# A change to a kernel

A Trainium2 kernel in Tile. Each change is traced through the code before it is run; then its result is given, and at the end why.

## The inputs

From the reference program:

~~~python
D_MODEL = 2048
BATCH = 1
SEQ = 256
DEPTH = 1
CHUNK = 64
HG_HEADS = 8
HG_DK = 128
HG_DV = 128
HG_WIDTH = HG_HEADS * HG_DV
AT_HEADS = 16
AT_DH = 64
AT_WIDTH = AT_HEADS * AT_DH
LEFT_CHUNKS = 8
BAND = (LEFT_CHUNKS + 1) * CHUNK
REL_CLIP = 256
N_REL = 2 * REL_CLIP + 1
D_FF = 4 * D_MODEL
N_BRANCH = 2
EPS = 1e-6
D_IN = 4 * HG_WIDTH + 3 * AT_WIDTH + N_BRANCH * D_MODEL
SPLIT_POINTS = (HG_WIDTH, 2 * HG_WIDTH, 3 * HG_WIDTH, 4 * HG_WIDTH,
                4 * HG_WIDTH + AT_WIDTH, 4 * HG_WIDTH + 2 * AT_WIDTH, 4 * HG_WIDTH + 3 * AT_WIDTH)
kernel_name = "hybrid_hgrn2_chunkattn_gated_block"
_drawn_inputs = setup_inputs
def setup_inputs(seed: int = 0) -> dict:
    key = jax.random.key(seed)
    ks = jax.random.split(key, 13)
    f32 = jnp.float32
    x = jax.random.normal(ks[0], (BATCH, SEQ, D_MODEL), f32)
    w_in = jax.random.normal(ks[1], (DEPTH, D_MODEL, D_IN), f32) * D_MODEL ** -0.5
    lb_logits = jax.random.normal(ks[2], (DEPTH + 1, HG_WIDTH), f32)
    hg_norm_w = 1.0 + 0.02 * jax.random.normal(ks[3], (DEPTH, HG_DV), f32)
    rel_bias = 0.1 * jax.random.normal(ks[4], (DEPTH, AT_HEADS, N_REL), f32)
    w_branch_a = jax.random.normal(ks[5], (DEPTH, HG_WIDTH, D_MODEL), f32) * HG_WIDTH ** -0.5
    w_branch_b = jax.random.normal(ks[6], (DEPTH, AT_WIDTH, D_MODEL), f32) * AT_WIDTH ** -0.5
    w_out = jax.random.normal(ks[7], (DEPTH, D_MODEL, D_MODEL), f32) * D_MODEL ** -0.5
    norm_mix_w = 1.0 + 0.02 * jax.random.normal(ks[8], (DEPTH, D_MODEL), f32)
    norm_mlp_w = 1.0 + 0.02 * jax.random.normal(ks[9], (DEPTH, D_MODEL), f32)
    w_up = jax.random.normal(ks[10], (DEPTH, D_MODEL, D_FF), f32) * D_MODEL ** -0.5
    w_down = jax.random.normal(ks[11], (DEPTH, D_FF, D_MODEL), f32) * D_FF ** -0.5
    norm_final_w = 1.0 + 0.02 * jax.random.normal(ks[12], (D_MODEL,), f32)
    return {"x": x, "w_in": w_in, "lb_logits": lb_logits, "hg_norm_w": hg_norm_w,
            "rel_bias": rel_bias, "w_branch_a": w_branch_a, "w_branch_b": w_branch_b,
            "w_out": w_out, "norm_mix_w": norm_mix_w, "norm_mlp_w": norm_mlp_w,
            "w_up": w_up, "w_down": w_down, "norm_final_w": norm_final_w}
def setup_inputs(seed=0):
    import zlib
    import numpy as np
    out = dict(_drawn_inputs(seed))
    spreads = {}
    factors = {'hg_norm_w': 21.624,
     'rel_bias': 44.645,
     'norm_mix_w': 5.431,
     'norm_mlp_w': 14.59,
     'norm_final_w': 24.835}
    for name, (base, spread) in spreads.items():
        noise = np.random.default_rng([zlib.crc32(name.encode()), seed]).standard_normal(out[name].shape)
        drawn = base * np.exp(spread * noise) if base else spread * noise
        out[name] = __import__('jax').numpy.asarray(drawn.astype(out[name].dtype))
    for name, factor in factors.items():
        out[name] = (out[name] * factor).astype(out[name].dtype)
    return out
~~~

## The kernel

This version passes the check below. Lines that stand in the diff are not repeated here, as marked.

~~~python
from contextlib import ExitStack
import concourse.bass as bass
import concourse.tile as tile
from concourse import mybir
from concourse._compat import with_exitstack
from concourse.masks import make_identity
F32 = mybir.dt.float32
F32R = mybir.dt.float32r
I32 = mybir.dt.int32
AF = mybir.ActivationFunctionType
ALU = mybir.AluOpType
AX = mybir.AxisListType
PSUM = bass.MemoryType.PSUM
P = 128
T = 256
NM = T // P
D = 2048
KD = D // P
FF = 8192
NC = 512
CH = 64
EPS = 1e-6
HG = 1024
DK = 128
NH = 4
NEG = -1e30
LN_MIN = 2.0 ** -64
C_HQ, C_HF, C_HI, C_HG = 0, HG, 2 * HG, 3 * HG
C_AQ, C_AK, C_AV = 4 * HG, 5 * HG, 6 * HG
C_GA, C_GB = 7 * HG, 7 * HG + D
def bc(ap, pos, n):
    dims = [list(d) for d in ap.ap]
    dims.insert(pos, [0, n])
    return bass.AP(tensor=ap.tensor, offset=ap.offset, ap=dims)
def rev(ap):
    (p, n), (step, size) = ap.ap
    return bass.AP(tensor=ap.tensor, offset=ap.offset + (size - 1) * step, ap=[[p, n], [-step, size]])
@with_exitstack
# ... lines 39 to 46 stand in the diff
    w_in, w_branch_a, w_branch_b = w_in[0], w_branch_a[0], w_branch_b[0]
# ... lines 48 to 62 stand in the diff
    nc.gpsimd.memset(ones, 1.0)
    mhalf = const.tile([P, 4], F32, name="mhalf")
    nc.gpsimd.memset(mhalf, -0.5)
    def split(hi, lo, src):
        nc.scalar.copy(hi, src)
        nc.vector.tensor_tensor(lo, src, hi.bitcast(F32), op=ALU.subtract)
    def rsqrt(dst, ssq, n, width):
# ... lines 70 to 137 stand in the diff
    lm = const.tile([P, 8], F32, name="lm")
    e01 = const.tile([P, 2, 8], F32, name="e01")
    nc.vector.tensor_tensor(lm, l0, l1, op=ALU.max)
    nc.vector.tensor_tensor(e01[:, 0, :], l0, lm, op=ALU.subtract)
    nc.vector.tensor_tensor(e01[:, 1, :], l1, lm, op=ALU.subtract)
    nc.scalar.activation(e01, e01, AF.Exp)
    nc.vector.tensor_tensor(lm, e01[:, 0, :], e01[:, 1, :], op=ALU.add)
    nc.vector.reciprocal(lm, lm)
    nc.vector.tensor_tensor(lb, e01[:, 0, :], lm, op=ALU.mult)
    nc.vector.tensor_scalar(omlb, lb, -1.0, 1.0, op0=ALU.mult, op1=ALU.add)
    LEVELS = (1, 2, 4, 8, 16, 32)
    masks = const.tile([P, len(LEVELS), 64], F32, name="masks")
    nc.gpsimd.memset(masks, 1.0)
    for i, B in enumerate(LEVELS):
        v = masks[:, i, :].rearrange("p (n b) -> p n b", b=B)
        nc.gpsimd.affine_select(v, v, pattern=[[-2 * B, 64 // B], [0, B]], compare_op=ALU.is_ge,
# ... lines 154 to 160 stand in the diff
    nc.scalar.dma_start(hgw, bass.AP(tensor=hg_norm_w.tensor, offset=hg_norm_w.offset, ap=[[0, P], [1, DK]]))
# ... lines 162 to 220 stand in the diff
            npair = 2 * T // (2 * B)
            v = lambda a: a.rearrange("p h t -> p (h t)").rearrange("p (n u b) -> p n u b", u=2, b=B)
            bv, kv, qv = v(b), v(kk), v(q)
            ref = bc(bv[:, :, 0, B - 1], 2, B)
            e = hp.tile([P, npair, 2, B], F32, name=f"e{n}_{B}", tag="e", bufs=2)
            kl = kls[i % 2]
            klv = v(kl)
            nc.vector.tensor_tensor(e[:, :, 1, :], bv[:, :, 1, :], ref, op=ALU.subtract)
            if B > 1:
                nc.vector.tensor_tensor(e[:, :, 0, :], ref, bv[:, :, 0, :], op=ALU.subtract)
                nc.scalar.activation(e, e, AF.Exp)
                nc.vector.tensor_tensor(klv[:, :, 0, :], kv[:, :, 0, :], e[:, :, 0, :], op=ALU.mult)
            else:
                nc.scalar.activation(e[:, :, 1, :], e[:, :, 1, :], AF.Exp)
                nc.vector.tensor_copy(klv[:, :, 0, :], kv[:, :, 0, :])
            qr = hp.tile([P, npair, B], F32, name=f"qr{n}_{B}", tag="qr", bufs=2)
            nc.vector.tensor_tensor(qr, qv[:, :, 1, :], e[:, :, 1, :], op=ALU.mult)
            qf = qr.rearrange("p n b -> p (n b)")
            ps = ps_sm.tile([P, 2, NM, 64], F32, name=f"ps{n}_{B}", tag="sm")
            for h in range(2):
                for m in range(NM):
                    nc.tensor.matmul(ps[:, h, m, :], kl[:, h, m * P:(m + 1) * P],
                                     qf[:, (2 * h + m) * 64:(2 * h + m + 1) * 64], start=True, stop=True)
            dst = sd.rearrange("p h m t -> p (h m) t").rearrange("p a (n u b) -> p a n u b", u=2, b=B)[:, :, :, 1, :]
            src = ps.rearrange("p h m t -> p (h m) t").rearrange("p a (n b) -> p a n b", b=B)
            mask = bc(masks[:, i, :].rearrange("p (n b) -> p n b", b=B).bitcast(I32), 1, 2 * NM)
            nc.vector.copy_predicated(dst, mask, src)
        e1 = hp.tile([P, 2, T], F32, name=f"e1{n}", tag="e", bufs=2)
        nc.scalar.activation(e1, b, AF.Exp)
        e2 = hp.tile([P, 2, 4, CH], F32, name=f"e2{n}", tag="e", bufs=2)
        bch = b.rearrange("p h (c t) -> p (h c) t", t=CH)
        nc.vector.tensor_tensor(e2.rearrange("p h c t -> p (h c) t"), bc(bch[:, :, CH - 1], 2, CH), bch, op=ALU.subtract)
        nc.scalar.activation(e2, e2, AF.Exp)
        ql = hp.tile([P, 2, T], F32, name=f"ql{n}", tag="ql", bufs=1)
        nc.vector.tensor_tensor(ql[:, :, CH:], q[:, :, CH:], e1[:, :, CH:], op=ALU.mult)
        kc = hp.tile([P, 2, T], F32, name=f"kc{n}", tag="kc", bufs=1)
        nc.vector.tensor_tensor(kc, kk, e2.rearrange("p h c t -> p h (c t)"), op=ALU.mult)
        ps = ps_sm.tile([P, 2, NM, 64], F32, name=f"ps{n}_64", tag="sm")
        for h in range(2):
            for m in range(NM):
                nc.tensor.matmul(ps[:, h, m, :], kc[:, h, m * P:(m + 1) * P],
                                 ql[:, h, m * P + CH:(m + 1) * P], start=True, stop=True)
        nc.vector.tensor_copy(sd[0:CH, :, :, CH:], ps[0:CH])
        for h in range(2):
            nc.vector.tensor_scalar(kc[:, h, 0:CH], kc[:, h, 0:CH], e1[:, h, 2 * CH - 1:2 * CH], None, op0=ALU.mult)
            nc.vector.tensor_scalar(ql[:, h, 3 * CH:], ql[:, h, 3 * CH:], e1[:, h, 3 * CH - 1:3 * CH], None, op0=ALU.mult)
        ps = ps_sm.tile([P, 2, P], F32, name=f"ps{n}_128", tag="sm")
        for h in range(2):
            nc.tensor.matmul(ps[:, h, :], kc[:, h, 0:P], ql[:, h, P:T], start=True, stop=True)
        so = hp.tile([P, 2, P], F32, name=f"so{n}", tag="so", bufs=2)
        nc.scalar.copy(so, ps)
        qk = hp.tile([P, 2, T], F32, name=f"qk{n}", tag="e", bufs=2)
        nc.vector.tensor_tensor(qk, q, kk, op=ALU.mult)
        psd = ps_sm.tile([P, 2, NM], F32, name=f"psd{n}", tag="sm")
        for h in range(2):
            for m in range(NM):
                nc.tensor.matmul(psd[:, h, m:m + 1], qk[:, h, m * P:(m + 1) * P], ones, start=True, stop=True)
        dg = small.tile([P, 2, NM], F32, name=f"dg{n}", tag="dg")
        nc.vector.tensor_copy(dg, psd)
        return sd, so, dg
    ya = []
# ... lines 282 to 288 stand in the diff
                c = slice((h0 + h) * DK, (h0 + h + 1) * DK)
                if m:
                    nc.tensor.matmul(po[:, h, :], so[:, h, :], vs[0][:, c], start=True, stop=False)
                nc.tensor.matmul(po[:, h, :], sd[:, h, m, :], vs[m][:, c], start=m == 0, stop=True)
            o = hp.tile([P, 2, DK], F32, name=f"o{n}{m}", tag="o", bufs=3)
            for h in range(2):
                c = slice((h0 + h) * DK, (h0 + h + 1) * DK)
                nc.vector.scalar_tensor_tensor(o[:, h, :], vs[m][:, c], dg[:, h, m:m + 1], po[:, h, :],
                                               op0=ALU.mult, op1=ALU.add)
            sq = hp.tile([P, 2, DK], F32, name=f"osq{n}{m}", tag="o", bufs=3)
            s2 = small.tile([P, 2], F32, name=f"os{n}{m}", tag="os")
            nc.scalar.activation(sq, o, AF.Square)
            nc.vector.tensor_reduce(s2, sq, axis=AX.X, op=ALU.add)
            ro = small.tile([P, 2], F32, name=f"ro{n}{m}", tag="ro")
            rsqrt(ro, s2, DK, 2)
            for h in range(2):
                c = slice((h0 + h) * DK, (h0 + h + 1) * DK)
                nc.vector.scalar_tensor_tensor(o[:, h, :], o[:, h, :], ro[:, h:h + 1], gws[m][:, c],
                                               op0=ALU.mult, op1=ALU.mult)
            tp = ps_tp.tile([P, 2, P], F32, name=f"tpo{n}{m}", tag="tp")
# ... lines 309 to 340 stand in the diff
        bias = bp.tile([P, T], F32, name=f"bias{hd}", tag="bias", bufs=3)
        rb = rel_bias[hd]
# ... lines 343 to 350 stand in the diff
        mx = small.tile([P, 2], F32, name=f"mx{hd}", tag="mx")
        nc.vector.tensor_reduce(mx[:, 0:1], s[:, 0:P], axis=AX.X, op=ALU.max, negate=True)
        nc.vector.tensor_reduce(mx[:, 1:2], s[:, P:], axis=AX.X, op=ALU.max, negate=True)
        sums = small.tile([P, 2], F32, name=f"sum{hd}", tag="sums")
        nc.scalar.activation(s[:, 0:P], s[:, 0:P], AF.Exp, bias=mx[:, 0:1], accum_out=sums[:, 0:1])
        nc.scalar.activation(s[:, P:], s[:, P:], AF.Exp, bias=mx[:, 1:2], accum_out=sums[:, 1:2])
        rs = small.tile([P, 2], F32, name=f"rs{hd}", tag="rs")
        nc.vector.reciprocal(rs, sums)
        tp = ps_tp.tile([P, 3, P], F32, name=f"tpp{hd}", tag="tp")
        for i in range(3):
            nc.tensor.transpose(tp[:, i, :], s[:, i * P:(i + 1) * P], ident)
        pt = bp.tile([P, 3, P], F32, name=f"pt{hd}", tag="pt", bufs=2)
# ... lines 363 to 369 stand in the diff
            c = slice(P * pr + 64 * j, P * pr + 64 * j + 64)
            nc.tensor.matmul(po[:, 0, j, :], pt[:, 0, :], vs[0][:, c], start=True, stop=True)
            nc.tensor.matmul(po[:, 1, j, :], pt[:, 1, :], vs[0][:, c], start=True, stop=False)
            nc.tensor.matmul(po[:, 1, j, :], pt[:, 2, :], vs[1][:, c], start=False, stop=True)
        o = bp.tile([P, NM, 2, 64], F32, name=f"oa{g}{pr}", tag="oa", bufs=2)
        for j, (pt, rs) in enumerate(hds):
            for m in range(NM):
                nc.vector.tensor_scalar(o[:, m, j, :], po[:, m, j, :], rs[:, m:m + 1], None, op0=ALU.mult)
        tp = ps_tp.tile([P, NM, P], F32, name=f"tpa{g}{pr}", tag="tp")
        for m in range(NM):
# ... lines 380 to 419 stand in the diff
    ssq2 = small.tile([P, NM, 4], F32, name="ssq2", tag="ssq2")
    hT = []
    for n in range(4):
        for m in range(NM):
            t = mp.tile([P, NC], F32, name=f"h1_{n}_{m}", tag="h1", bufs=8)
# ... lines 425 to 485 stand in the diff
    import concourse.bacc as _bacc
    import concourse.tile as _tile
    from concourse import mybir as _mybir
# ... lines 489 to 496 stand in the diff
        dt = _mybir.dt.from_np(_np.dtype(dtype))
        args.append(nc.dram_tensor(f"out_{i}_dram", shape, dt, kind="ExternalOutput").ap())
    with _tile.TileContext(nc) as tc:
        tile_hybrid_block(tc, *args)
    r = _run(nc, [arrays], core_ids=[0])
    got = tuple(r.results[0][f"out_{i}_dram"] for i in range(len(_OUTS)))
    return got[0]
~~~

## The check

Each version is built for the chip and then run in the instruction-level simulator with its race detector on. The run must end, and the outputs must be finite and agree with the reference within bounds. A version can fail by a data race, a semaphore race, a deadlock, NaN or inf, wrong values, a read of memory that it has not written, or a refusal by the build. The simulator fills memory that was never written with NaN and refuses most reads of bytes that still belong to an earlier tile. Tile gives a tile its slot at its first write; tiles of one tag take their slots in the order in which the code first writes them, while other ready work may be reordered; a deadlock over slots is found when the kernel is built.

## Change 1, to the kernel above

~~~diff
--- before.py
+++ after.py
@@ -39,8 +39,8 @@
 def tile_hybrid_block(
     ctx: ExitStack,
     tc: tile.TileContext,
-    x, w_in, lb_logits, hg_norm_w, rel_bias, w_branch_a, w_branch_b,
-    w_out, norm_mix_w, norm_mlp_w, w_up, w_down, norm_final_w, out,
+    x, x_t, cols, w_in, hg_norm_w, rel_bias, w_branch_a, w_branch_b,
+    w_out, w_up, w_down, norm_final_w, out,
 ):
     nc = tc.nc
     x, out = x[0], out[0]
@@ -48,15 +48,14 @@
     w_out, w_up, w_down, rel_bias = w_out[0], w_up[0], w_down[0], rel_bias[0]
     const = ctx.enter_context(tc.tile_pool(name="const", bufs=1))
     wpool = ctx.enter_context(tc.tile_pool(name="wpool", bufs=1))
-    apool = ctx.enter_context(tc.tile_pool(name="apool", bufs=16))
+    apool = ctx.enter_context(tc.tile_pool(name="apool", bufs=8))
     small = ctx.enter_context(tc.tile_pool(name="small", bufs=4))
-    ps_acc = ctx.enter_context(tc.tile_pool(name="ps_acc", bufs=4, space=PSUM))
+    ps_acc = ctx.enter_context(tc.tile_pool(name="ps_acc", bufs=2, space=PSUM))
     ps_tp = ctx.enter_context(tc.tile_pool(name="ps_tp", bufs=2, space=PSUM))
     ps_sm = ctx.enter_context(tc.tile_pool(name="ps_sm", bufs=2, space=PSUM))
-    vecs = const.tile([48, P], F32, name="vecs")
-    nc.scalar.dma_start(vecs[0:16, :], norm_mix_w[0].rearrange("(a p) -> a p", p=P))
-    nc.scalar.dma_start(vecs[16:32, :], norm_mlp_w[0].rearrange("(a p) -> a p", p=P))
-    nc.scalar.dma_start(vecs[32:48, :], lb_logits.rearrange("l (a p) -> (l a) p", p=P))
+    vt = const.tile([P, 48], F32, name="vt")
+    nc.scalar.dma_start(vt, cols)
+    wmix, wmlp = vt[:, 0:16], vt[:, 16:32]
     ident = const.tile([P, P], F32, name="ident")
     make_identity(nc, ident)
     ones = const.tile([P, 1], F32, name="ones")
@@ -70,68 +69,116 @@
         ms = small.tile([P, width], F32, name="ms", tag=f"ms{width}")
         nc.vector.tensor_scalar(ms, ssq, 1.0 / n, EPS, op0=ALU.mult, op1=ALU.add)
         nc.gpsimd.tensor_tensor(dst, ms, mhalf[:, :width], op=ALU.pow)
-    def act_tiles(what):
-        return [(apool.tile([P, 4, T], F32R, name=f"{what}h{c}", tag="act"),
-                 apool.tile([P, 4, T], F32R, name=f"{what}l{c}", tag="act"))
-                for c in range(1)][0]
+    def new_act(what):
+        return apool.tile([P, 4, 2, T], F32R, name=f"act_{what}", tag="act")
     def transpose4(src, what):
         tp = ps_tp.tile([P, 4, P], F32, name=f"tp_{what}", tag="tp")
         for j in range(4):
             nc.tensor.transpose(tp[:, j, :], src[:, j * P:(j + 1) * P], ident)
         return tp
-    def gemm(lhs, w, n0, nkt, what, ncols=NC):
-        acc = [ps_acc.tile([P, NC], F32, name=f"acc_{what}_{m}", tag="acc") for m in range(NM)]
-        for k4 in range(nkt // 4):
-            raw = wpool.tile([P, 4, NC], F32, name=f"raw_{what}_{k4}", tag="raw", bufs=3)
-            nc.sync.dma_start(
-                raw[:, :, :ncols],
-                w[k4 * 4 * P:(k4 + 1) * 4 * P, n0:n0 + ncols].rearrange("(a p) n -> p a n", p=P),
-            )
-            for k2 in range(2):
-                wh = wpool.tile([P, 2, NC], F32R, name=f"wh_{what}_{k4}_{k2}", tag="wh", bufs=4)
-                wl = wpool.tile([P, 2, NC], F32R, name=f"wl_{what}_{k4}_{k2}", tag="wl", bufs=4)
+    def weights(w, n0, nkt, ncols, what, step=None):
+        kpr = 4 * NC // ncols
+        half = kpr // 2
+        for k0 in range(0, nkt, kpr):
+            raw = wpool.tile([P, 4 * NC], F32, name=f"raw_{what}_{k0}", tag="raw", bufs=3)
+            raw = raw.rearrange("p (a n) -> p a n", n=ncols)
+            dstep = step or kpr
+            for i in range(0, kpr, dstep):
+                nc.sync.dma_start(
+                    raw[:, i:i + dstep, :],
+                    w[(k0 + i) * P:(k0 + i + dstep) * P, n0:n0 + ncols].rearrange("(a p) n -> p a n", p=P),
+                )
+            for i in range(0, kpr, half):
+                wh = wpool.tile([P, 2 * NC], F32R, name=f"wh_{what}_{k0 + i}", tag="wh", bufs=4)
+                wl = wpool.tile([P, 2 * NC], F32R, name=f"wl_{what}_{k0 + i}", tag="wl", bufs=4)
+                wh = wh.rearrange("p (a n) -> p a n", n=ncols)
+                wl = wl.rearrange("p (a n) -> p a n", n=ncols)
                 with tc.high_priority(offset=2000):
-                    split(wh[:, :, :ncols], wl[:, :, :ncols], raw[:, 2 * k2:2 * k2 + 2, :ncols])
-                for j in range(2):
-                    kt = 4 * k4 + 2 * k2 + j
-                    xh, xl = lhs[kt // 4]
-                    for m in range(NM):
-                        h = xh[:, kt % 4, m * P:(m + 1) * P]
-                        lo = xl[:, kt % 4, m * P:(m + 1) * P]
-                        a = acc[m][:, :ncols]
-                        nc.tensor.matmul(a, h, wh[:, j, :ncols], start=kt == 0, stop=False)
-                        nc.tensor.matmul(a, h, wl[:, j, :ncols], start=False, stop=False)
-                        nc.tensor.matmul(a, lo, wh[:, j, :ncols], start=False, stop=kt == nkt - 1)
+                    sstep = min(half, dstep)
+                    for a in range(0, half, sstep):
+                        split(wh[:, a:a + sstep], wl[:, a:a + sstep], raw[:, i + a:i + a + sstep])
+                for j in range(half):
+                    yield k0 + i + j, wh[:, j, :], wl[:, j, :]
+    def new_acc(what):
+        return ps_acc.tile([P, 2, NC], F32, name=f"acc_{what}", tag="acc")
+    def gemm(lhs, w, n0, nkt, what, tail=0):
+        acc = new_acc(what)
+        def mm(m, kt, wh, wl):
+            h = lhs[kt // 4][:, kt % 4, 0, m * P:(m + 1) * P]
+            lo = lhs[kt // 4][:, kt % 4, 1, m * P:(m + 1) * P]
+            nc.tensor.matmul(acc[:, m, :], h, wh, start=kt == 0, stop=False)
+            nc.tensor.matmul(acc[:, m, :], h, wl, start=False, stop=False)
+            nc.tensor.matmul(acc[:, m, :], lo, wh, start=False, stop=kt == nkt - 1)
+        held = []
+        for kt, wh, wl in weights(w, n0, nkt, NC, what):
+            if kt >= nkt - tail:
+                held.append((kt, wh, wl))
+                continue
+            for m in range(NM):
+                mm(m, kt, wh, wl)
+        for m in range(NM):
+            for a in held:
+                mm(m, *a)
         return acc
+    def gemm_t(rhs, w, n0, nkt, what, before=None, step=None):
+        acc = new_acc(what)
+        for kt, wh, wl in weights(w, n0, nkt, T, what, step):
+            if before:
+                before(kt)
+            r = rhs[kt // 4][:, kt % 4]
+            for cb in range(2):
+                c = slice(cb * P, (cb + 1) * P)
+                if kt:
+                    nc.tensor.matmul(acc[:, cb, 0:T], wl[:, c], r[:, 0, :], start=False, stop=False)
+                nc.tensor.matmul(acc[:, cb, :], wh[:, c], r.rearrange("p u t -> p (u t)"),
+                                 start=kt == 0, stop=kt == nkt - 1)
+                if kt == 0:
+                    nc.tensor.matmul(acc[:, cb, 0:T], wl[:, c], r[:, 0, :], start=False, stop=False)
+        return acc
+    def add_parts(dst, acc):
+        nc.scalar.copy(dst, acc[:, :, T:])
+        nc.vector.tensor_tensor(dst, acc[:, :, 0:T], dst, op=ALU.add)
     hpool_cm = tc.tile_pool(name="hpool", bufs=1, reuse_waits="tile")
     hp = hpool_cm.__enter__()
-    tpv = ps_sm.tile([P, 48], F32, name="tpv", tag="sm")
-    nc.tensor.transpose(tpv, vecs, ident[:48, :48])
-    vt = const.tile([P, 48], F32, name="vt")
-    nc.vector.tensor_copy(vt, tpv)
-    wmix, wmlp = vt[:, 0:16], vt[:, 16:32]
-    ssq = small.tile([P, NM, 4], F32, name="ssqx", tag="ssqx")
-    xT = []
-    for c in range(4):
-        hi = apool.tile([P, 4, T], F32R, name=f"xTh{c}", tag="act")
-        lo = apool.tile([P, 4, T], F32R, name=f"xTl{c}", tag="act")
-        for m in range(NM):
-            xt = hp.tile([P, NC], F32, name=f"x_{c}_{m}", tag="tok", bufs=8)
-            eng = nc.scalar if m == 0 else nc.sync
-            eng.dma_start(xt, x[m * P:(m + 1) * P, c * NC:(c + 1) * NC])
-            tp = transpose4(xt, f"x{c}{m}")
-            tmp = hp.tile([P, 4, P], F32, name=f"xw_{c}_{m}", tag="tmp", bufs=4)
-            nc.vector.tensor_tensor(tmp, tp, bc(wmix[:, 4 * c:4 * c + 4], 2, P), op=ALU.mult)
-            split(hi[:, :, m * P:(m + 1) * P], lo[:, :, m * P:(m + 1) * P], tmp)
-            junk = hp.tile([P, NC], F32, name=f"xsq_{c}_{m}", tag="tmp", bufs=4)
-            nc.scalar.activation(junk, xt, AF.Square, accum_out=ssq[:, m, c:c + 1])
-        xT.append((hi, lo))
-    ssum = small.tile([P, NM], F32, name="ssum", tag="ssum")
-    nc.vector.tensor_reduce(ssum, ssq, axis=AX.X, op=ALU.add)
+    xT = [new_act(f"x{c}") for c in range(4)]
+    xsq = []
+    def prep_x(kt):
+        step = 2 if kt < 4 else 4
+        if kt % step:
+            return
+        c, a = kt // 4, kt % 4
+        xw = hp.tile([P, 4, T], F32, name=f"xw{kt}", tag="t4", bufs=4)[:, :step]
+        nc.scalar.dma_start(xw, x_t[:, kt:kt + step, :])
+        sq = hp.tile([P, 4, T], F32, name=f"xsq{kt}", tag="t4", bufs=4)[:, :step]
+        with tc.high_priority(offset=2000):
+            tmp = hp.tile([P, 4, T], F32, name=f"xg{kt}", tag="t4", bufs=4)[:, :step]
+            nc.vector.tensor_tensor(tmp, xw, bc(wmix[:, kt:kt + step], 2, T), op=ALU.mult)
+            split(xT[c][:, a:a + step, 0, :], xT[c][:, a:a + step, 1, :], tmp)
+        nc.gpsimd.tensor_tensor(sq, xw, xw, op=ALU.mult)
+        for j in range(step):
+            if kt + j == 0:
+                xsq.append(hp.tile([P, T], F32, name="xss", tag="xss"))
+                nc.gpsimd.tensor_copy(xsq[0], sq[:, j])
+            else:
+                nc.gpsimd.tensor_tensor(xsq[0], xsq[0], sq[:, j], op=ALU.add)
+    def rows(factors, what):
+        wide = small.tile([P, NM, P], F32, name=f"wide_{what}", tag="wide", bufs=2)
+        nc.vector.tensor_copy(wide, bc(factors, 2, P))
+        tp = ps_tp.tile([P, NM, P], F32, name=f"tp_{what}", tag="tp")
+        for m in range(NM):
+            nc.tensor.transpose(tp[:, m, :], wide[:, m, :], ident)
+        r = const.tile([P, T], F32, name=f"rows_{what}")
+        nc.vector.tensor_copy(r, tp.rearrange("p m t -> p (m t)"))
+        return r
+    acc_f0 = gemm_t(xT, w_in, C_HF, KD, "hf0", before=prep_x, step=2)
+    pss = ps_sm.tile([P, NM], F32, name="pss", tag="sm")
+    for m in range(NM):
+        nc.tensor.matmul(pss[:, m:m + 1], xsq[0][:, m * P:(m + 1) * P], ones, start=True, stop=True)
     rstd = const.tile([P, NM], F32, name="rstd")
-    rsqrt(rstd, ssum, D, NM)
-    rstd8 = const.tile([P, NM], F32, name="rstd8")
-    nc.vector.tensor_scalar(rstd8, rstd, 0.125, None, op0=ALU.mult)
+    rsqrt(rstd, pss, D, NM)
+    rstd_t = rows(rstd, "rstd")
+    rstd8_t = const.tile([P, T], F32, name="rstd8_t")
+    nc.vector.tensor_scalar(rstd8_t, rstd_t, 0.125, None, op0=ALU.mult)
     l0, l1 = vt[:, 32:40], vt[:, 40:48]
     lb = const.tile([P, 8], F32, name="lb")
     omlb = const.tile([P, 8], F32, name="omlb")
@@ -154,7 +201,7 @@
                                 fill=0.0, base=0, channel_multiplier=1)
         nc.gpsimd.affine_select(v, v, pattern=[[2 * B, 64 // B], [0, B]], compare_op=ALU.is_ge,
                                 fill=0.0, base=B - 1, channel_multiplier=-1)
-    reset = const.tile([P, NH * T], F32, name="reset")
+    reset = const.tile([P, 2 * T], F32, name="reset")
     nc.gpsimd.memset(reset, 1.0)
     nc.gpsimd.memset(reset.rearrange("p (c t) -> p c t", t=CH)[:, :, 0:1], 0.0)
     hgw = const.tile([P, DK], F32, name="hgw")
@@ -162,59 +209,59 @@
     kls = [const.tile([P, 2, T], F32, name=f"kl{i}") for i in range(2)]
     for kl in kls:
         nc.gpsimd.memset(kl, 0.0)
-    def z_gemm(col, what):
-        return gemm(xT, w_in, col, KD, what)
-    def hf_chunk(g):
-        acc = z_gemm(C_HF + g * NC, f"hf{g}")
-        gt = hp.tile([P, NH, T], F32, name=f"g{g}", tag="t4", bufs=7)
-        for m in range(NM):
-            f = hp.tile([P, NC], F32, name=f"f{g}{m}", tag="tmp", bufs=4)
-            nc.scalar.activation(f, acc[m], AF.Sigmoid, scale=rstd[:, m:m + 1])
-            tp = transpose4(f, f"f{g}{m}")
-            for h in range(NH):
-                hh = g * NH + h
-                nc.vector.tensor_scalar(gt[:, h, m * P:(m + 1) * P], tp[:, h, :],
-                                        omlb[:, hh:hh + 1], lb[:, hh:hh + 1], op0=ALU.mult, op1=ALU.add)
-        kk = hp.tile([P, NH, T], F32, name=f"kk{g}", tag="t4", bufs=7)
-        nc.vector.tensor_scalar(kk, gt, -1.0, 1.0, op0=ALU.mult, op1=ALU.add)
-        nc.vector.tensor_scalar(gt, gt, LN_MIN, None, op0=ALU.max)
-        nc.scalar.activation(gt, gt, AF.Ln)
-        b = hp.tile([P, NH, T], F32, name=f"b{g}", tag="t4", bufs=7)
+    def h2(what, bufs=8):
+        return hp.tile([P, 2, T], F32, name=what, tag="h2", bufs=bufs)
+    def z_t(col, what, dst, factor):
+        acc = gemm_t(xT, w_in, col, KD, what)
+        add_parts(dst, acc)
+        nc.vector.tensor_tensor(dst, dst, bc(factor, 1, 2), op=ALU.mult)
+        return dst
+    def hf_pair(u):
+        f = h2(f"f{u}")
+        if u == 0:
+            add_parts(f, acc_f0)
+            nc.vector.tensor_tensor(f, f, bc(rstd_t, 1, 2), op=ALU.mult)
+        else:
+            z_t(C_HF + u * T, f"hf{u}", f, rstd_t)
+        nc.scalar.activation(f, f, AF.Sigmoid)
+        for h in range(2):
+            hh = 2 * u + h
+            nc.vector.tensor_scalar(f[:, h, :], f[:, h, :], omlb[:, hh:hh + 1], lb[:, hh:hh + 1],
+                                    op0=ALU.mult, op1=ALU.add)
+        kk = h2(f"kk{u}")
+        nc.vector.tensor_scalar(kk, f, -1.0, 1.0, op0=ALU.mult, op1=ALU.add)
+        nc.vector.tensor_scalar(f, f, LN_MIN, None, op0=ALU.max)
+        nc.scalar.activation(f, f, AF.Ln)
+        b = h2(f"b{u}")
         nc.vector.tensor_tensor_scan(b.rearrange("p h t -> p (h t)"), reset,
-                                     gt.rearrange("p h t -> p (h t)"), 0.0, ALU.mult, ALU.add)
+                                     f.rearrange("p h t -> p (h t)"), 0.0, ALU.mult, ALU.add)
         return kk, b
-    def hq_chunk(g):
-        acc = z_gemm(C_HQ + g * NC, f"hq{g}")
-        q = hp.tile([P, NH, T], F32, name=f"q{g}", tag="t4", bufs=7)
-        for m in range(NM):
-            s = hp.tile([P, NC], F32, name=f"sq{g}{m}", tag="tmp", bufs=4)
-            nc.scalar.activation(s, acc[m], AF.Sigmoid, scale=rstd[:, m:m + 1])
-            nc.vector.scalar_tensor_tensor(s, acc[m], rstd[:, m:m + 1], s, op0=ALU.mult, op1=ALU.mult)
-            tp = transpose4(s, f"q{g}{m}")
-            nc.vector.tensor_scalar(q[:, :, m * P:(m + 1) * P], tp, DK ** -0.5, None, op0=ALU.mult)
+    def hq_pair(u):
+        q = z_t(C_HQ + u * T, f"hq{u}", h2(f"q{u}"), rstd_t)
+        s = h2(f"sq{u}")
+        nc.scalar.activation(s, q, AF.Sigmoid)
+        nc.vector.scalar_tensor_tensor(q, q, DK ** -0.5, s, op0=ALU.mult, op1=ALU.mult)
         return q
     def v_chunk(g):
-        acc = z_gemm(C_HI + g * NC, f"hi{g}")
+        acc = gemm(xT, w_in, C_HI + g * NC, KD, f"hi{g}")
         vs = []
         for m in range(NM):
             v = hp.tile([P, NC], F32, name=f"v{g}{m}", tag="tok", bufs=8)
-            nc.scalar.activation(v, acc[m], AF.Copy, scale=rstd[:, m:m + 1])
+            nc.scalar.activation(v, acc[:, m, :], AF.Copy, scale=rstd[:, m:m + 1])
             vs.append(v)
         return vs
     def hg_chunk(g):
-        acc = z_gemm(C_HG + g * NC, f"hg{g}")
+        acc = gemm(xT, w_in, C_HG + g * NC, KD, f"hg{g}")
         gws = []
         for m in range(NM):
             s = hp.tile([P, NC], F32, name=f"gw{g}{m}", tag="tok", bufs=8)
-            nc.scalar.activation(s, acc[m], AF.Sigmoid, scale=rstd[:, m:m + 1])
-            nc.vector.scalar_tensor_tensor(s, acc[m], rstd[:, m:m + 1], s, op0=ALU.mult, op1=ALU.mult)
+            nc.scalar.activation(s, acc[:, m, :], AF.Sigmoid, scale=rstd[:, m:m + 1])
+            nc.vector.scalar_tensor_tensor(s, acc[:, m, :], rstd[:, m:m + 1], s, op0=ALU.mult, op1=ALU.mult)
             s3 = s.rearrange("p (h d) -> p h d", d=DK)
             nc.vector.tensor_tensor(s3, s3, bc(hgw, 1, NH), op=ALU.mult)
             gws.append(s)
         return gws
-    def hgrn_scores(g, h0, kk, b, q):
-        n = f"{g}{h0}"
-        kk, b, q = (a[:, h0:h0 + 2, :] for a in (kk, b, q))
+    def hgrn_scores(n, kk, b, q):
         sd = hp.tile([P, 2, NM, P], F32, name=f"sd{n}", tag="sd", bufs=2)
         nc.gpsimd.memset(sd, 0.0)
         for i, B in enumerate(LEVELS):
@@ -282,7 +329,7 @@
     def hgrn_out(g, h0, sc, vs, gws):
         sd, so, dg = sc
         n = f"{g}{h0}"
-        hi, lo = ya[g]
+        hi, lo = ya[g][:, :, 0, :], ya[g][:, :, 1, :]
         for m in range(NM):
             po = ps_sm.tile([P, 2, DK], F32, name=f"po{n}{m}", tag="sm")
             for h in range(2):
@@ -309,32 +356,23 @@
             for h in range(2):
                 nc.tensor.transpose(tp[:, h, :], o[:, h, :], ident)
             split(hi[:, h0:h0 + 2, m * P:(m + 1) * P], lo[:, h0:h0 + 2, m * P:(m + 1) * P], tp)
-    def new_act(what):
-        return (apool.tile([P, 4, T], F32R, name=f"{what}h", tag="act"),
-                apool.tile([P, 4, T], F32R, name=f"{what}l", tag="act"))
-    kb, qs, scs = [], [], []
     for g in range(2):
-        kb.append(hf_chunk(g))
-        qs.append(hq_chunk(g))
         ya.append(new_act(f"ya{g}"))
-        scs.append([hgrn_scores(g, h0, *kb[g], qs[g]) for h0 in (0, 2)])
+        scs = []
+        for u in (2 * g, 2 * g + 1):
+            kk, b = hf_pair(u)
+            q = hq_pair(u)
+            scs.append(hgrn_scores(u, kk, b, q))
         vs = v_chunk(g)
         gws = hg_chunk(g)
-        for i, h0 in enumerate((0, 2)):
-            hgrn_out(g, h0, scs[g][i], vs, gws)
+        for i in range(2):
+            hgrn_out(g, 2 * i, scs[i], vs, gws)
     hpool_cm.__exit__(None, None, None)
     bpool_cm = tc.tile_pool(name="bpool", bufs=1, reuse_waits="tile")
     bp = bpool_cm.__enter__()
     yb = []
-    def tokT_chunk(col, what, scale):
-        acc = z_gemm(col, what)
-        t = bp.tile([P, 4, T], F32, name=f"{what}T", tag="qk", bufs=4)
-        for m in range(NM):
-            s = bp.tile([P, NC], F32, name=f"{what}s{m}", tag="tmp", bufs=3)
-            nc.scalar.activation(s, acc[m], AF.Copy, scale=scale[:, m:m + 1])
-            tp = transpose4(s, f"{what}{m}")
-            nc.vector.tensor_copy(t[:, :, m * P:(m + 1) * P], tp)
-        return t
+    def qk_chunk(col, what, factor):
+        return z_t(col, what, bp.tile([P, 2, T], F32, name=f"{what}T", tag="qk", bufs=8), factor)
     def attn_head(g, j, pr, qT, kT):
         hd = g * 8 + 2 * pr + j
         r = slice(64 * j, 64 * j + 64)
@@ -343,8 +381,8 @@
         nc.gpsimd.dma_start(bias, bass.AP(tensor=rb.tensor, offset=rb.offset + P + 1, ap=[[1, P], [1, T]]))
         nc.gpsimd.memset(bias[0:CH, 0:CH], NEG)
         ps = ps_sm.tile([P, 3 * P], F32, name=f"s{hd}", tag="sm")
-        nc.tensor.matmul(ps[:, 0:P], qT[r, pr, 0:P], kT[r, pr, 0:P], start=True, stop=True)
-        nc.tensor.matmul(ps[:, P:], qT[r, pr, P:T], kT[r, pr, :], start=True, stop=True)
+        nc.tensor.matmul(ps[:, 0:P], qT[r, 0:P], kT[r, 0:P], start=True, stop=True)
+        nc.tensor.matmul(ps[:, P:], qT[r, P:T], kT[r, :], start=True, stop=True)
         s = bp.tile([P, 3 * P], F32, name=f"sb{hd}", tag="s", bufs=2)
         nc.vector.tensor_tensor(s[:, 0:P], ps[:, 0:P], rev(bias[:, 0:P]), op=ALU.add)
         nc.vector.tensor_tensor(s[:, P:], ps[:, P:], rev(bias), op=ALU.add)
@@ -363,7 +401,7 @@
         nc.scalar.copy(pt, tp)
         return pt, rs
     def attn_pair(g, pr, qT, kT, vs):
-        hi, lo = yb[g]
+        hi, lo = yb[g][:, :, 0, :], yb[g][:, :, 1, :]
         hds = [attn_head(g, j, pr, qT, kT) for j in range(2)]
         po = ps_sm.tile([P, NM, 2, 64], F32, name=f"pa{g}{pr}", tag="sm")
         for j, (pt, rs) in enumerate(hds):
@@ -380,40 +418,36 @@
             nc.tensor.transpose(tp[:, m, :], o[:, m].rearrange("p j d -> p (j d)"), ident)
         split(hi[:, pr, :], lo[:, pr, :], tp.rearrange("p m t -> p (m t)"))
     def gate_chunk(col, what):
-        acc = z_gemm(col, what)
-        gs = []
-        for m in range(NM):
-            s = bp.tile([P, NC], F32, name=f"{what}g{m}", tag="gate", bufs=16)
-            nc.scalar.activation(s, acc[m], AF.Sigmoid, scale=rstd[:, m:m + 1])
-            gs.append(s)
-        return gs
+        s = bp.tile([P, 2, T], F32, name=f"gate_{what}", tag="gate", bufs=16)
+        z_t(col, what, s, rstd_t)
+        nc.scalar.activation(s, s, AF.Sigmoid)
+        return s
     for g in range(2):
-        qT = tokT_chunk(C_AQ + g * NC, f"aq{g}", rstd8)
-        kT = tokT_chunk(C_AK + g * NC, f"ak{g}", rstd)
-        acc = z_gemm(C_AV + g * NC, f"av{g}")
+        qT = [qk_chunk(C_AQ + g * NC + i * T, f"aq{g}{i}", rstd8_t) for i in range(2)]
+        kT = [qk_chunk(C_AK + g * NC + i * T, f"ak{g}{i}", rstd_t) for i in range(2)]
+        acc = gemm(xT, w_in, C_AV + g * NC, KD, f"av{g}")
         vs = []
         for m in range(NM):
             v = bp.tile([P, NC], F32, name=f"av{g}{m}", tag="av", bufs=4)
-            nc.scalar.activation(v, acc[m], AF.Copy, scale=rstd[:, m:m + 1])
+            nc.scalar.activation(v, acc[:, m, :], AF.Copy, scale=rstd[:, m:m + 1])
             vs.append(v)
         yb.append(new_act(f"yb{g}"))
         for pr in range(4):
-            attn_pair(g, pr, qT, kT, vs)
-    ga = [gate_chunk(C_GA + n * NC, f"ga{n}") for n in range(4)]
-    gb = [gate_chunk(C_GB + n * NC, f"gb{n}") for n in range(4)]
+            attn_pair(g, pr, qT[pr // 2][:, pr % 2, :], kT[pr // 2][:, pr % 2, :], vs)
+    ga = [gate_chunk(C_GA + n * T, f"ga{n}") for n in range(8)]
+    gb = [gate_chunk(C_GB + n * T, f"gb{n}") for n in range(8)]
     mT = []
-    for n in range(4):
-        acc = gemm(ya, w_branch_a, n * NC, 8, f"ba{n}")
-        for m in range(NM):
-            nc.vector.tensor_tensor(ga[n][m], acc[m], ga[n][m], op=ALU.mult)
-        acc = gemm(yb, w_branch_b, n * NC, 8, f"bb{n}")
-        hi, lo = new_act(f"m{n}")
-        for m in range(NM):
-            nc.vector.tensor_tensor(gb[n][m], acc[m], gb[n][m], op=ALU.mult)
-            nc.vector.tensor_tensor(gb[n][m], gb[n][m], ga[n][m], op=ALU.add)
-            tp = transpose4(gb[n][m], f"m{n}{m}")
-            split(hi[:, :, m * P:(m + 1) * P], lo[:, :, m * P:(m + 1) * P], tp)
-        mT.append((hi, lo))
+    for n in range(8):
+        for y, w, gate, what in ((ya, w_branch_a, ga[n], "ba"), (yb, w_branch_b, gb[n], "bb")):
+            acc = gemm_t(y, w, n * T, 8, f"{what}{n}")
+            t = bp.tile([P, 2, T], F32, name=f"{what}s{n}", tag="br", bufs=2)
+            add_parts(t, acc)
+            nc.vector.tensor_tensor(gate, t, gate, op=ALU.mult)
+        nc.vector.tensor_tensor(gb[n], gb[n], ga[n], op=ALU.add)
+        if n % 2 == 0:
+            mT.append(new_act(f"m{n // 2}"))
+        k = slice(2 * (n % 2), 2 * (n % 2) + 2)
+        split(mT[-1][:, k, 0, :], mT[-1][:, k, 1, :], gb[n])
     bpool_cm.__exit__(None, None, None)
     mp = ctx.enter_context(tc.tile_pool(name="mpool", bufs=1, reuse_waits="tile"))
     h1 = [[None] * NM for _ in range(4)]
@@ -425,61 +459,69 @@
             nc.scalar.dma_start(t, x[m * P:(m + 1) * P, n * NC:(n + 1) * NC])
             h1[n][m] = t
         acc = gemm(mT, w_out, n * NC, KD, f"wo{n}")
-        hi, lo = new_act(f"h{n}")
+        hT.append(new_act(f"h{n}"))
+        hi, lo = hT[n][:, :, 0, :], hT[n][:, :, 1, :]
         for m in range(NM):
             t = h1[n][m]
-            nc.vector.tensor_tensor(t, acc[m], t, op=ALU.add)
+            nc.vector.tensor_tensor(t, acc[:, m, :], t, op=ALU.add)
             tp = transpose4(t, f"h{n}{m}")
             tmp = mp.tile([P, 4, P], F32, name=f"hw_{n}_{m}", tag="tmp", bufs=4)
             nc.vector.tensor_tensor(tmp, tp, bc(wmlp[:, 4 * n:4 * n + 4], 2, P), op=ALU.mult)
             split(hi[:, :, m * P:(m + 1) * P], lo[:, :, m * P:(m + 1) * P], tmp)
             junk = mp.tile([P, NC], F32, name=f"hsq_{n}_{m}", tag="tmp", bufs=4)
             nc.scalar.activation(junk, t, AF.Square, accum_out=ssq2[:, m, n:n + 1])
-        hT.append((hi, lo))
     ssum2 = small.tile([P, NM], F32, name="ssum2", tag="ssum")
     nc.vector.tensor_reduce(ssum2, ssq2, axis=AX.X, op=ALU.add)
     rstd2 = const.tile([P, NM], F32, name="rstd2")
     rsqrt(rstd2, ssum2, D, NM)
+    rstd2_t = rows(rstd2, "rstd2")
     wf = mp.tile([P, D], F32, name="wf")
     nc.scalar.dma_start(wf, bass.AP(tensor=norm_final_w.tensor, offset=norm_final_w.offset, ap=[[0, P], [1, D]]))
     ssq3 = small.tile([P, NM, 4], F32, name="ssq3", tag="ssq3")
+    ssum3 = small.tile([P, NM], F32, name="ssum3", tag="ssum")
+    rstd3 = const.tile([P, NM], F32, name="rstd3")
     NQ = 4
     for qd in range(NQ):
+        last = qd == NQ - 1
         uT = []
-        for c in range(4):
-            col = qd * (FF // NQ) + c * NC
-            acc = gemm(hT, w_up, col, KD, f"up{qd}{c}")
-            hi, lo = new_act(f"u{qd}{c}")
-            for m in range(NM):
-                r = mp.tile([P, NC], F32, name=f"r{qd}{c}{m}", tag="tmp", bufs=4)
-                nc.scalar.activation(r, acc[m], AF.Relu, scale=rstd2[:, m:m + 1])
-                nc.vector.tensor_tensor(r, r, r, op=ALU.mult)
-                tp = transpose4(r, f"u{qd}{c}{m}")
-                split(hi[:, :, m * P:(m + 1) * P], lo[:, :, m * P:(m + 1) * P], tp)
-            uT.append((hi, lo))
+        for c in range(8):
+            acc = gemm_t(hT, w_up, qd * (FF // NQ) + c * T, KD, f"up{qd}{c}")
+            r = mp.tile([P, 2, T], F32, name=f"r{qd}{c}", tag="tmp", bufs=4)
+            add_parts(r, acc)
+            nc.vector.scalar_tensor_tensor(r, r, 0.0, bc(rstd2_t, 1, 2), op0=ALU.max, op1=ALU.mult)
+            nc.scalar.activation(r, r, AF.Square)
+            if c % 2 == 0:
+                uT.append(new_act(f"u{qd}{c}"))
+            k = slice(2 * (c % 2), 2 * (c % 2) + 2)
+            split(uT[-1][:, k, 0, :], uT[-1][:, k, 1, :], r)
         for n in range(4):
-            acc = gemm(uT, w_down[qd * (FF // NQ):(qd + 1) * (FF // NQ), :], n * NC, KD, f"dn{qd}{n}")
+            end = last and n == 3
+            acc = gemm(uT, w_down[qd * (FF // NQ):(qd + 1) * (FF // NQ), :], n * NC, KD, f"dn{qd}{n}",
+                       tail=4 if end else 0)
             for m in range(NM):
                 t = h1[n][m]
-                nc.vector.tensor_tensor(t, acc[m], t, op=ALU.add)
-                if qd == NQ - 1:
-                    junk = mp.tile([P, NC], F32, name=f"ysq_{n}_{m}", tag="tmp", bufs=4)
-                    nc.scalar.activation(junk, t, AF.Square, accum_out=ssq3[:, m, n:n + 1])
+                nc.vector.tensor_tensor(t, acc[:, m, :], t, op=ALU.add)
+                if not last:
+                    continue
+                junk = mp.tile([P, NC], F32, name=f"ysq_{n}_{m}", tag="tmp", bufs=4)
+                nc.scalar.activation(junk, t, AF.Square, accum_out=ssq3[:, m, n:n + 1])
+                if not end:
                     nc.vector.tensor_tensor(t, t, wf[:, n * NC:(n + 1) * NC], op=ALU.mult)
-    ssum3 = small.tile([P, NM], F32, name="ssum3", tag="ssum")
-    nc.vector.tensor_reduce(ssum3, ssq3, axis=AX.X, op=ALU.add)
-    rstd3 = const.tile([P, NM], F32, name="rstd3")
-    rsqrt(rstd3, ssum3, D, NM)
-    for n in range(4):
-        for m in range(NM):
-            t = h1[n][m]
-            if (n + m) % 2:
-                nc.scalar.activation(t, t, AF.Copy, scale=rstd3[:, m:m + 1])
-            else:
-                nc.vector.tensor_scalar(t, t, rstd3[:, m:m + 1], None, op0=ALU.mult)
-            (nc.sync if m else nc.scalar).dma_start(out[m * P:(m + 1) * P, n * NC:(n + 1) * NC], t)
-_INS = ["x", "w_in", "lb_logits", "hg_norm_w", "rel_bias", "w_branch_a", "w_branch_b", "w_out",
-        "norm_mix_w", "norm_mlp_w", "w_up", "w_down", "norm_final_w"]
+                    continue
+                nc.vector.tensor_reduce(ssum3[:, m:m + 1], ssq3[:, m, :], axis=AX.X, op=ALU.add)
+                rsqrt(rstd3[:, m:m + 1], ssum3[:, m:m + 1], D, 1)
+                f = rstd3[:, m:m + 1]
+                for i in range(4):
+                    t = h1[i][m]
+                    if i == 3:
+                        nc.vector.scalar_tensor_tensor(t, t, f, wf[:, i * NC:(i + 1) * NC], op0=ALU.mult, op1=ALU.mult)
+                    elif i == 2:
+                        nc.vector.tensor_scalar(t, t, f, None, op0=ALU.mult)
+                    else:
+                        nc.scalar.activation(t, t, AF.Copy, scale=f)
+                    (nc.sync if i % 2 else nc.scalar).dma_start(out[m * P:(m + 1) * P, i * NC:(i + 1) * NC], t)
+_INS = ["x", "x_t", "cols", "w_in", "hg_norm_w", "rel_bias", "w_branch_a", "w_branch_b", "w_out",
+        "w_up", "w_down", "norm_final_w"]
 _OUTS = [((1, 256, 2048), "float32")]
 def kernel(**inputs):
     import numpy as _np
@@ -489,8 +531,11 @@
     from concourse.bass_utils import run_bass_kernel_spmd as _run
     nc = _bacc.Bacc("TRN2", target_bir_lowering=False, num_devices=1)
     arrays, args = {}, []
+    inputs = {n: _np.asarray(a) for n, a in inputs.items()}
+    inputs["x_t"] = inputs["x"][0].T.reshape(16, 128, 256).transpose(1, 0, 2)
+    inputs["cols"] = _np.concatenate([inputs[n].reshape(16, 128).T for n in ("norm_mix_w", "norm_mlp_w", "lb_logits")], 1)
     for name in _INS:
-        a = _np.asarray(inputs[name])
+        a = _np.ascontiguousarray(inputs[name])
         arrays[f"in_{name}_dram"] = a
         args.append(nc.dram_tensor(f"in_{name}_dram", a.shape, _mybir.dt.from_np(a.dtype), kind="ExternalInput").ap())
     for i, (shape, dtype) in enumerate(_OUTS):
~~~

### Trace

1. Hunks in order.
 - Signature: adds `x_t`, `cols`; drops `lb_logits` and two norm weights.
 - Pools: `apool` bufs 16→8, `ps_acc` 4→2; `vt` is now loaded by DMA.
 - `new_act` gives `[P, 4, 2, T]`; `weights` is a generator; `gemm` gains `tail`; `gemm_t`, `add_parts`, `prep_x`, `rows` are new (tags t4, xss, wide).
 - `reset` halves to 2*T. HGRN heads go in pairs (tag h2, 8 slots).
 - Attention q/k, gates and branches use `gemm_t` (tags qk, gate, br).
 - The MLP up half is transposed; the final norm is folded into the last down gemm.
 - The host builds `x_t` and `cols`.

2. Host arrays. `x[0].T` is (2048,256), reshaped (16,128,256) and transposed to (128,16,256), so feature kt*128+p sits at [p,kt]. `cols` joins three (128,16) blocks into (128,48). `lb_logits` (2,1024) becomes 16 columns, 32:40 for row 0 and 40:48 for row 1, which matches `l0, l1`. `ascontiguousarray` closes layout.

3. PSUM space. `new_acc` is `[P, 2, NC]` F32, 4 KiB, two banks; two slots make 4 banks, plus `ps_tp` 2 and `ps_sm` 2: 8 of 8. Each matmul output `acc[:, m, :]` or `acc[:, cb, :]` is at most 2 KiB, one bank.

4. Does `gemm_t` break its accumulation by starting twice in a bank? At kt=0 the first matmul is `wh[:, c]` over 512 columns with `start=True`; `wl` then adds to 0:T with start False. At kt=1 `wl` adds to 0:T, then `wh` to all. At kt=15 the `wh` matmul comes last, with stop True. One start per bank, covering every column. The Trainium skill's PSUM page says that a first-flagged matmul clears the bits of the whole bank; here none follows. Columns 0:T hold wh·h + wl·h and T: hold wh·lo; `add_parts` sums them. The three products are those of the old gemm.

5. `weights` indices. For ncols=T: kpr=8, half=4. With step=2 the DMAs cover i=0,2,4,6, and splits take a=0,2 of each half, raw rows i+a to i+a+2, each filled by one DMA. For NC: kpr=4, half=2, split in one go. For nkt=8 with T, k0 is 0 only. The yields lie outside the `high_priority` block. raw stays 8 KiB, wh and wl 4 KiB.

6. `tail=4`: kt 12..15 are held, which keeps two wh and two wl tiles out of four slots each. All come from the final k0, so nothing later in that gemm wants a slot. m=0 gets kt=12..15, stopping at 15, then m=1 does, in another bank. The vector read of bank 0 beside PE writes to bank 1 does not collide.

7. Is `xT` written before gemm reads it? `before(kt)` runs before `r` is read. Calls act at kt=0 (tiles 0,1), 2 (2,3), 4, 8 and 12 (four each): all 16 are written. Tag t4 is first written as xw, xg, sq, since sq's first write is the gpsimd multiply. With four slots: xw0, xg0, sq0, xw2; xg2 needs a slot back, and xw0's comes from xg0 and the gpsimd multiply, both independent of later tiles. No cycle.

8. Sum of squares: `gpsimd.tensor_copy(xsq[0], sq[:, 0])` writes first, then adds. All are SBUF operands, legal for gpsimd. The `pss` matmul puts the token on the partition; vector reads it from PSUM in `rsqrt`. `rows`: the transpose of `wide[:, m, :]` gives the token factor along the free axis on every partition, as the `[P, T]` multiplications need. `rstd8_t` is 0.125 of it.

9. Does holding `acc_f0` block? It waits for rstd, which uses sm and tp banks only. The next acc is hq0, in the second slot.

10. Tag act, 8 slots: xT 4, ya 2, yb 2 fill it. `m0` first writes after gb7's gemm last reads xT, with the gates in their own 16 slots. h0..h3 take ya/yb slots after the branch loop, which all precedes `w_out`. u0..u3 take mT's slots; the next qd's u waits for down gemms earlier in code. No cycle.

11. Tag h2: f0, kk0, b0, q0, s0, f1, kk1, b1 fill 8; q1 takes f0's slot, free after the scan. sd and so have two slots for u=0,1; u=2 waits for `hgrn_out` of g=0, earlier in code. `reset` `[P, 512]` matches the scan's 512.

12. Head indexing. `C_HF + u*T` with cb gives head 2u+cb, as in `omlb[:, hh:hh+1]`. `qT[pr // 2][:, pr % 2, :]` is column block pr. `mT` index 2*(n%2)+cb in tile n//2 is k-tile 2n+cb; uT likewise. MLP: max(r,0)·rstd2 squared equals the old value, rstd2 being positive.

13. `bc(rstd_t, 1, 2)` takes a tile, as `bc(hgw, 1, NH)` did. The DVE add takes one PSUM input, `acc[:, :, 0:T]`; it needs `dst` from the scalar copy, so scalar and vector reads of the bank are ordered.

14. SBUF during bpool, bytes per partition, small tiles padded to 32. wpool 57344; apool 8×8192=65536. const: vt 192, ident 512, masks 1536, reset 2048, hgw 512, kl 4096, three row tiles 3072, nine small ones 320: 12288. small: wide 2048 plus eleven tags×128=1408: 3456. bpool: qk 16384, bias 3072, s 3072, pt 3072, oa 2048, av 8192, gate 32768, br 4096: 72704. Total 211328, against 224−16=about 208 KiB: about 1,500 to spare.

15. A recount of step 14 against the version before, whose sum passes: const 11808, small 1408, bpool 74752, total 210848. Growth is 480 bytes. The SBUF page gives the 208 KiB figure as approximate, so a small risk remains.

16. Ending. `ssq3[:, m, :]` has columns 0..2 from earlier n and column 3 just written before the reduce. h1[0..2] are multiplied by wf once after their Square; h1[3] gets `f` and wf together. `rsqrt` of width 1 uses tag ms1. Each out block is stored once.

17. Weighing: no fault found. The riskiest new access is the half-bank `wl` accumulation in `gemm_t`, closed by the kt=0 `wh` matmul with `start=kt == 0` over all 512 columns; next is the narrow space margin. The forecast is a pass.

Verdict before the run: it passes the check (chance of passing: 87 in 100).

### Result

The version passed the check.

## Why change 1 passed

A near version was refused by the build:

~~~text
AssertionError: tensor_tensor: in0 and in1 cannot both be in PSUM; an instruction reads at most one non-scalar input from PSUM (copy one to SBUF first)
  line 541, in kernel: tile_hybrid_block(tc, *args)
  line 359, in tile_hybrid_block: kk, b = hf_pair(u)
  line 218, in hf_pair: add_parts(f, acc_f0)
  line 136, in add_parts: nc.vector.tensor_tensor(dst, acc[:, :, 0:T], acc[:, :, T:], op=ALU.add)
~~~

From that version to this one:

~~~diff
--- before.py
+++ after.py
@@ -129,10 +129,14 @@
             for cb in range(2):
                 c = slice(cb * P, (cb + 1) * P)
+                if kt:
+                    nc.tensor.matmul(acc[:, cb, 0:T], wl[:, c], r[:, 0, :], start=False, stop=False)
                 nc.tensor.matmul(acc[:, cb, :], wh[:, c], r.rearrange("p u t -> p (u t)"),
                                  start=kt == 0, stop=kt == nkt - 1)
-                nc.tensor.matmul(acc[:, cb, 0:T], wl[:, c], r[:, 0, :], start=False, stop=kt == nkt - 1)
+                if kt == 0:
+                    nc.tensor.matmul(acc[:, cb, 0:T], wl[:, c], r[:, 0, :], start=False, stop=False)
         return acc
     def add_parts(dst, acc):
-        nc.vector.tensor_tensor(dst, acc[:, :, 0:T], acc[:, :, T:], op=ALU.add)
+        nc.scalar.copy(dst, acc[:, :, T:])
+        nc.vector.tensor_tensor(dst, acc[:, :, 0:T], dst, op=ALU.add)
     hpool_cm = tc.tile_pool(name="hpool", bufs=1, reuse_waits="tile")
     hp = hpool_cm.__enter__()
@@ -144,9 +148,9 @@
             return
         c, a = kt // 4, kt % 4
-        xw = hp.tile([P, 4, T], F32, name=f"xw{kt}", tag="t4", bufs=7)[:, :step]
+        xw = hp.tile([P, 4, T], F32, name=f"xw{kt}", tag="t4", bufs=4)[:, :step]
         nc.scalar.dma_start(xw, x_t[:, kt:kt + step, :])
-        sq = hp.tile([P, 4, T], F32, name=f"xsq{kt}", tag="t4", bufs=7)[:, :step]
+        sq = hp.tile([P, 4, T], F32, name=f"xsq{kt}", tag="t4", bufs=4)[:, :step]
         with tc.high_priority(offset=2000):
-            tmp = hp.tile([P, 4, T], F32, name=f"xg{kt}", tag="t4", bufs=7)[:, :step]
+            tmp = hp.tile([P, 4, T], F32, name=f"xg{kt}", tag="t4", bufs=4)[:, :step]
             nc.vector.tensor_tensor(tmp, xw, bc(wmix[:, kt:kt + step], 2, T), op=ALU.mult)
             split(xT[c][:, a:a + step, 0, :], xT[c][:, a:a + step, 1, :], tmp)
@@ -206,5 +210,5 @@
     for kl in kls:
         nc.gpsimd.memset(kl, 0.0)
-    def h2(what, bufs=6):
+    def h2(what, bufs=8):
         return hp.tile([P, 2, T], F32, name=what, tag="h2", bufs=bufs)
     def z_t(col, what, dst, factor):
~~~

The easiest place to break was `add_parts`, which must join the two halves of one accumulator, both in PSUM. The passing version first runs `nc.scalar.copy(dst, acc[:, :, T:])`, then `nc.vector.tensor_tensor(dst, acc[:, :, 0:T], dst, op=ALU.add)`. The add has one PSUM input and one SBUF input, and the second line's use of `dst` orders it after the copy.

The near version instead wrote `nc.vector.tensor_tensor(dst, acc[:, :, 0:T], acc[:, :, T:], op=ALU.add)`. The builder refused it: "in0 and in1 cannot both be in PSUM". The traceback names that line, reached through `add_parts(f, acc_f0)` in `hf_pair`, so the cause is pinned. The rule comes from the message. The Trainium skill's PSUM page gives the same limit, and adds that trn2 reads a second PSUM tensor as zeros without an error, so the refusal guards against wrong sums.

The same hunk reorders `gemm_t`. At kt=0 `wh` comes first with `start=kt == 0` over all 512 columns, and later `wl` only adds to 0:T, so no second start clears the bank's bits. That the old order would have failed is not run.

The trace in hindsight. The forecast was right. Step 13 decided it: it counts one PSUM input in the vector add and notes that the add waits for the scalar copy. Step 17 named the half-bank accumulation riskiest, yet the refused line was the add.

Step 9 is wrong on one point: emptying `acc_f0` does not wait for rstd, because `add_parts(f, acc_f0)` reads only the accumulator and the multiply by `rstd_t` comes after it. Its answer, that the held slot does not block, stands. 

The recounts agree: 211328 bytes with bpool, about 1,500 under about 208 KiB; 69632 for hpool; growth 480. The pass settles step 15's doubt about space for the builder only. The tag order, slot waits and `tail` of steps 6, 7, 10 and 11 built and ran clean in the simulator.

To carry over. When a change places two partial sums side by side in PSUM and adds them afterwards, check that the vector add takes at most one tensor input from PSUM and that the other part is first copied to SBUF.
